# A change to a kernel

A Trainium2 kernel in raw Bass. Each change is traced through the code before it is run; then its result is given, and at the end why.

## The inputs

From the reference program:

~~~python
D_MODEL = 2048
BATCH = 1
SEQ = 512
DEPTH = 2
DEC_BATCH = 1
DEC_SEQ = 32
PAST_LEN = 256
CHUNK = 64
N_MIXERS = 2
N_HEADS = 16
HEAD_DIM = D_MODEL // N_HEADS
N_ATTN = (DEPTH + 1) // 2
N_HGRN = DEPTH // 2
Q_BLOCK = 128
SUB_CHUNK = 16
N_PROJ = 4
EPS = 1e-6
LB_FLOOR = 1e-30
kernel_name = 'stickbreak_hgrn2_streaming_step'
_drawn_inputs = setup_inputs
def setup_inputs(seed: int = 0) -> dict:
    key = jax.random.key(seed)
    ks = jax.random.split(key, 13)
    nrm = jax.random.normal
    scale = D_MODEL ** -0.5
    return {
        'x_prompt': nrm(ks[0], (BATCH, SEQ, D_MODEL), jnp.float32),
        'x_sample': nrm(ks[1], (DEC_BATCH, DEC_SEQ, D_MODEL), jnp.float32),
        'cache_k': nrm(ks[2], (N_ATTN, DEC_BATCH, PAST_LEN, N_HEADS, HEAD_DIM), jnp.float32),
        'cache_v': nrm(ks[3], (N_ATTN, DEC_BATCH, PAST_LEN, N_HEADS, HEAD_DIM), jnp.float32),
        'state_hgrn': 0.5 * nrm(ks[4], (N_HGRN, DEC_BATCH, N_HEADS, HEAD_DIM, HEAD_DIM), jnp.float32),
        'norm_w': 1.0 + 0.02 * nrm(ks[5], (DEPTH, D_MODEL), jnp.float32),
        'w_in': scale * nrm(ks[6], (DEPTH, D_MODEL, N_PROJ * D_MODEL), jnp.float32),
        'w_out': scale * nrm(ks[7], (DEPTH, D_MODEL, D_MODEL), jnp.float32),
        'q_norm_w': 1.0 + 0.02 * nrm(ks[8], (N_ATTN, HEAD_DIM), jnp.float32),
        'k_norm_w': 1.0 + 0.02 * nrm(ks[9], (N_ATTN, HEAD_DIM), jnp.float32),
        'hgrn_norm_w': 1.0 + 0.02 * nrm(ks[10], (N_HGRN, HEAD_DIM), jnp.float32),
        'hgrn_lb': 0.5 * nrm(ks[11], (N_HGRN, D_MODEL), jnp.float32),
    }
def setup_inputs(seed=0):
    import zlib
    import numpy as np
    out = dict(_drawn_inputs(seed))
    spreads = {}
    factors = {'state_hgrn': 3.916, 'q_norm_w': 22.056, 'hgrn_norm_w': 5.002}
    for name, (base, spread) in spreads.items():
        noise = np.random.default_rng([zlib.crc32(name.encode()), seed]).standard_normal(out[name].shape)
        drawn = base * np.exp(spread * noise) if base else spread * noise
        out[name] = __import__('jax').numpy.asarray(drawn.astype(out[name].dtype))
    for name, factor in factors.items():
        out[name] = (out[name] * factor).astype(out[name].dtype)
    return out
~~~

## The kernel

This version passes the check below. Parts that the changes do not touch are left out, as marked.

~~~python
from contextlib import ExitStack
import concourse.bass as bass
from concourse import mybir
F32 = mybir.dt.float32
F32R = mybir.dt.float32r
BF16 = mybir.dt.bfloat16
I32 = mybir.dt.int32
ALU = mybir.AluOpType
ACT = mybir.ActivationFunctionType
P = 128
D = 2048
KT = D // P
H = 16
SEQ, SAMPLE, PAST = 512, 32, 256
T = SEQ + SAMPLE
HT = T // 2
NB = SEQ // P
LAST = T - P
SROW = P - SAMPLE
# ... lines 20 to 29 left out
IN_HALVES = H * HEAD_HALVES
# ... lines 31 to 33 left out
LAYER_TILES = LAYER_HALVES // 2
Z_COL = [0, 512, 896, 1152]
Z_LEN = [512, 384, 256, 128]
Z_PAST0, Z_PAST1, Z_NEW = 1280, 1312, 1344
# ... lines 38 to 44 stand in the diff
               5: [], 6: []}]
LAST_FILL = [{-1: range(0, 4), 0: [], 1: [4, 5, 6], 2: [7, 8], 3: [9, 10], 4: [11, 12], 5: [13], 6: [14]},
             {-1: range(0, 3), 0: [3, 4], 1: [5, 6], 2: [7, 8], 3: [9], 4: [10, 11], 5: [12], 6: [13, 14]}]
class Chain:
    def __init__(self, eng, sem):
        self.eng, self.sem, self.base, self.n = eng, sem, 0, 0
    def done(self, ins):
        ins.then_inc(self.sem, 1)
        self.n += 1
        return self.n
    def wait(self, mark=None):
        self.eng.wait_ge(self.sem, self.base + (self.n if mark is None else mark))
    def enter(self, i, first, per):
        self.outer, self.first, self.per = self.base + self.n, first, per
        self.base, self.n = i * per + self.outer, 0
# ... lines 60 to 62 left out
def encoder_step(nc, x_prompt, x_sample, cache_k, cache_v, state_hgrn, norm_w, w_in, w_out, q_norm_w, k_norm_w,
# ... lines 64 to 66 left out
    with ExitStack() as ctx:
        def sb(name, shape, dt=F32):
            return ctx.enter_context(nc.sbuf_tensor(name, shape, dt))
        def sem(name):
            return ctx.enter_context(nc.semaphore(name))
# ... lines 72 to 77 left out
        Y = sb("Y", [P, 4, T])
        rstd_x = sb("rstd_x", [P, T])
        ident = sb("ident", [P, P])
# ... lines 81 to 83 left out
        ones_r = sb("ones_r", [P, P], F32R)
        ones = ones_r[:].bitcast(F32)
        hide = sb("hide", [P, P], BF16)
        hide_last = sb("hide_last", [P, SAMPLE], BF16)
# ... lines 88 to 95 left out
        work = ctx.enter_context(nc.sbuf_tensor("work", [P, WORK], F32))
        def work_r(name, at, n):
            return nc.alloc_sbuf_tensor_at(name, [P, n], F32R, offset=work_at + 4 * at)[:]
        psum = ctx.enter_context(nc.psum_tensor("psum", [P, 8, 512], F32))
        acc = [psum[:, 0:2, 0:HT], psum[:, 2:4, 0:HT]]
        M = [psum[:, 4 + i, :] for i in range(4)]
# ... lines 102 to 127 left out
        sp_hi = work_r("sp_hi", c.at, Z_ALL)
        sp_lo = work_r("sp_lo", c.at + Z_ALL, Z_ALL)
        qk_hi = work_r("qk_hi", c.at, 2 * T).rearrange("p (b t) -> p b t", b=2)
        qk_lo = work_r("qk_lo", c.at + 2 * T, 2 * T).rearrange("p (b t) -> p b t", b=2)
        v_hi, v_lo = [work_r(n, c.at + 2 * Z_ALL + i * 3 * P, 3 * P).rearrange("p (b d) -> p b d", b=3)
# ... lines 133 to 136 left out
        lse = c(T)
        cum = c(T)
        qs, kk, qe, kd = c(T), c(T), c(T), c(T)
        eb = c(T)
        gate_r = g_tmp_r = c(T)
        dl = [c(T) for _ in range(2)]
        xl = [c(T) for _ in range(2)]
        A = c(SEQ + SAMPLE)
        v_nat_r = c(5 * P).rearrange("p (b d) -> p b d", b=5)
        kd_nat = c(5 * P).rearrange("p (b d) -> p b d", b=5)
# ... lines 147 to 152 stand in the diff
        x_sq = c(T)
        sq_sum = c(T)
        y_nat = [c(5 * P).rearrange("p (b d) -> p b d", b=5) for _ in range(2)]
        x_more = [work[:, c.at - 2 * T + i * T:c.at - T + i * T] for i in range(2)]
        x_tmp = [c(T) for _ in range(2)]
        x_sq_b = c(T)
        x_nat_s = c(D)[0:SAMPLE]
# ... lines 160 to 162 left out
        ones_f = c(P)
        x_in = x_old + x_new + x_more
        XB = len(x_in)
# ... lines 166 to 172 stand in the diff
        hi_ready = sem("hi_ready"); lo_ready = sem("lo_ready"); half_done = sem("half_done")
        evacuated = sem("evacuated")
        vecs_turned = sem("vecs_turned"); vecs_ready = sem("vecs_ready")
        x_turned = sem("x_turned"); x_copied = sem("x_copied"); x_scaled = sem("x_scaled")
        x_squared = sem("x_squared"); x_summed = sem("x_summed"); x_stored = [sem("x_stored0"), sem("x_stored1")]
        x_old_loaded = [sem("x_old_loaded0"), sem("x_old_loaded1")]
# ... lines 179 to 183 left out
        qk_normed = sem("qk_normed"); stage_b = sem("att_scores"); k_copied = sem("k_copied")
# ... lines 185 to 191 left out
        r_sig = sem("r_sig"); r_kexp = sem("r_kexp"); r_qk = sem("r_qk"); r_eb = sem("r_eb")
        r_kdx = sem("r_kdx"); r_kde = sem("r_kde"); r_kd = sem("r_kd")
        r_vT = sem("r_v_turned"); r_v = sem("r_v_copied"); r_kdT = sem("r_kd_turned"); r_kdn = sem("r_kd_copied")
        r_diff = sem("r_diff"); r_dexp = sem("r_dexp"); r_x = sem("r_x"); r_lev = sem("r_level_scores")
        r_put = sem("r_scores_put")
        r_diag_put = sem("r_diag_put")
        r_upd = sem("r_update"); r_state = sem("r_state")
        r_gls = sem("r_gate_ls"); r_glog = sem("r_gate_log"); r_gsig = sem("r_gate_sig"); r_gate = sem("r_gate")
        r_out = sem("r_out"); r_ocp = sem("r_out_copied"); r_ohi = sem("r_out_sq_hi"); r_olo = sem("r_out_sq_lo"); r_ssq = sem("r_out_sum"); r_orstd = sem("r_out_rstd")
        s_loaded = sem("s_loaded"); s_stored = sem("s_stored")
        y_turned = sem("y_turned"); y_copied = sem("y_copied"); y_stored = [sem("y_stored0"), sem("y_stored1")]
        NL = len(LEVELS)
        def added(l, n):
            return n + (l * LAYER_TILES + 4 * H + 1)
# ... lines 206 to 216 left out
        def _(sp_eng):
            xp = x_prompt[0].rearrange("(b p) c -> p b c", p=P)
            def half(g, slot, src):
                if not (isinstance(g, int) and g < RING):
                    sp_eng.wait_ge(lo_ready, g - RING + 1)
                sp_eng.dma_start(w_raw[:, slot], src).then_inc(raw_loaded[slot], 16)
# ... lines 223 to 227 left out
            def load_x(q):
                cols = slice(X_CHUNKS[q] * P, X_CHUNKS[q + 1] * P)
                sp_eng.dma_start(x_nat[:, :, cols], xp[:, :, cols]).then_inc(x_loaded[q], 16)
            sp_eng.dma_start(vec_rows[0:32, :], norm_w.rearrange("l (k p) -> (l k) p", p=P)).then_inc(vec_loaded, 16)
            sp_eng.dma_start(vec_rows[32:48, :], hgrn_lb.rearrange("l (k p) -> (l k) p", p=P)).then_inc(vec_loaded, 16)
            sp_eng.dma_start(vec_rows[48:49, :], q_norm_w).then_inc(vec_loaded, 16)
            sp_eng.dma_start(vec_rows[49:50, :], k_norm_w).then_inc(vec_loaded, 16)
            sp_eng.dma_start(vec_rows[50:51, :], hgrn_norm_w).then_inc(vec_loaded, 16)
            load_x(0)
            sp_eng.dma_start(x_nat_s, x_sample[0]).then_inc(x_s_loaded, 16)
# ... lines 238 to 240 left out
            sp_eng.wait_ge(x_copied, 1)
            load_x(3)
            sp_eng.wait_ge(x_copied, 3)
            first_half(2)
            load_x(4)
            sp_eng.wait_ge(x_copied, 5)
            first_half(3)
            for l in range(2):
                for u in range(4 if l == 0 else 0, HEAD_HALVES):
                    in_half(l, 0, u)
                with sp_eng.Fori(1, H) as h:
# ... lines 252 to 254 left out
                def out_pair(i, first, last):
                    for u in range(4):
                        half(i * 4 + (out0 + u), u, w_out_v[l][u // 2][:, :, bass.ds(i * (2 * P) + (u % 2) * P, P)])
                    for par in range(2):
                        if first:
                            if par == 0:
                                sp_eng.wait_ge(qk_normed if l == 0 else r_qk, H)
                            if par == 0:
                                for b, stored in enumerate((x_in_stored, x_stored)[l]):
                                    sp_eng.wait_ge(stored, stored_all(l, b))
                        else:
                            sp_eng.wait_ge(evacuated, added(l, i * 2 + (par - 2)))
                        sp_eng.dma_start(x_old[par], x_residual[bass.ds(i * 2 + par, 1)].rearrange("a p t -> (a p) t")
                                         ).then_inc(x_old_loaded[par], 16)
                out_pair(0, True, False)
                with sp_eng.Fori(1, KT // 2) as i:
                    out_pair(i, False, False)
            sp_eng.wait_ge(v_stored, 32 * H)
            sp_eng.wait_ge(k_stored, 32 * H)
            sp_eng.wait_ge(s_stored, 32 * H)
            for par in range(2):
                sp_eng.wait_ge(y_stored[par], 32 * (KT // 2))
                sp_eng.wait_ge(x_stored[par], 16 * (KT // 2))
        @block.gpsimd
        def _(pool):
            ch = Chain(pool, pool_chain)
            ch.done(pool.memset(ident[:], 0.0))
            ch.wait()
            pool.affine_select(out=ident[:], in_=ident[:], pattern=[[-1, P]], base=0, channel_multiplier=1,
                               compare_op=ALU.not_equal, fill=1.0).then_inc(ident_ready, 1)
# ... lines 285 to 293 left out
            ch.wait()
# ... lines 295 to 299 left out
            ch.done(pool.affine_select(out=hide_last[:], in_=hide_last[:], pattern=[[0, SAMPLE]], base=-SROW,
                                       channel_multiplier=1, compare_op=ALU.is_ge, fill=MASKED))
            ch.wait()
            ch.done(pool.affine_select(out=hide_last[:], in_=hide_last[:], pattern=[[1, SAMPLE]], base=SROW,
                                       channel_multiplier=-1, compare_op=ALU.is_gt, fill=MASKED))
            for m in LEVELS:
# ... lines 306 to 308 left out
                ch.wait()
                ch.done(pool.affine_select(out=v, in_=v, pattern=[[2 * m, 64 // m], [0, m]], base=m - 1,
                                           channel_multiplier=-1, compare_op=ALU.is_ge, fill=0.0))
                ch.wait()
            pool.wait_ge(ident_ready, 1)
            ch.done(pool.tensor_copy(neg_tri[:], tri_f))
            ch.done(pool.tensor_copy(neg_ones[:], neg_f))
            ch.done(pool.tensor_copy(ones_r[:], ones_f))
            pool.tensor_copy(ident_b[:], ident[:]).then_inc(consts_ready, 1)
            def add_squares(n, squares):
# ... lines 319 to 321 left out
                pool.tensor_tensor(sq_sum, sq_sum, squares, ALU.add).then_inc(x_summed, 1)
            for n in range(KT):
                add_squares(n, (x_sq, x_sq_b)[n % 2])
            pool.wait_ge(o_ready, H)
            pool.memset(sq_sum, 0.0).then_inc(pool_chain, 1)
            ch.n += 1
            ch.wait()
# ... lines 329 to 331 left out
        def _(pe):
# ... lines 333 to 353 left out
            def att_sums_and_turns(h):
                pe.wait_ge(qk_lo_ready, h + 1)
# ... lines 356 to 371 left out
            def att_scores(h):
                pe.wait_ge(qkn_lo_ready, h + 1)
# ... lines 374 to 381 left out
                for b in range(2):
                    pe.matmul(M[2][:, 384 + b * SAMPLE:384 + (b + 1) * SAMPLE], past_kT[:, b * P:(b + 1) * P],
                              qn[:, SEQ:T], start=False, stop=True, skip_group_check=True)
                pe.matmul(M[2][:, 448:480], kn[:, LAST:T], qn[:, SEQ:T], start=False, stop=False,
# ... lines 386 to 389 left out
                for b in range(NB):
                    mm = turn(M[3][:, b * P:(b + 1) * P], kn[:, b * P:(b + 1) * P])
                mm.then_inc(stage_b, 1)
            def att_cumulated(h):
                pe.wait_ge(sp_ready, h + 1)
                pe.wait_ge(k_copied, h + 1)
                turn(M[3][:, 0:P], kn[:, LAST:T])
# ... lines 397 to 400 left out
                for part_ in (sp_hi, sp_lo):
                    for b in range(NB):
                        for later in range(b + 1, NB):
# ... lines 404 to 411 left out
            def att_mixed(h):
# ... lines 413 to 415 left out
                pe.wait_ge(v_lo_ready, h + 1)
# ... lines 417 to 422 left out
                out = M[1][:, 384:384 + SAMPLE]
                pe.matmul(out, past_v[:, 0, :], za[:, Z_PAST0:Z_PAST0 + SAMPLE], start=True, stop=False)
                pe.matmul(out, past_v[:, 1, :], za[:, Z_PAST1:Z_PAST1 + SAMPLE], start=False, stop=False)
                pe.matmul(out, v_nat[:, 4, :], za[:, Z_NEW:Z_NEW + SAMPLE], start=False, stop=True).then_inc(stage_d, 1)
            def rec_turn_v(h):
# ... lines 428 to 430 left out
                for b in range(NB):
                    turn(M[3][:, b * P:(b + 1) * P], Y[:, 2, b * P:(b + 1) * P])
                turn(M[2][:, 0:P], Y[:, 2, LAST:T]).then_inc(r_vT, 1)
            def rec_level(h, i, bank):
                m = LEVELS[i]
                pe.wait_ge(r_x, h * NL + (i + 1))
                x = xl[i % 2]
                for b in range(NB):
                    rhs = x[:, b * P:(b + 1) * P].rearrange("p (b j) -> p b j", j=2 * m)[:, :, m:2 * m]
                    mm = pe.matmul(M[bank][:, b * 64:(b + 1) * 64], x[:, b * P:(b + 1) * P], rhs,
                                   start=True, stop=True)
                if m <= SAMPLE // 2:
                    rhs = x[:, SEQ:T].rearrange("p (b j) -> p b j", j=2 * m)[:, :, m:2 * m]
                    mm = pe.matmul(M[bank][:, 256:256 + SAMPLE // 2], x[:, LAST:T], rhs, start=True, stop=True)
# ... lines 445 to 458 stand in the diff
                    pe.wait_ge(r_kd, h + 1)
                    for b in range(NB):
                        turn(M[3][:, b * P:(b + 1) * P], kd[:, b * P:(b + 1) * P])
                    pe.wait_ge(r_diag_put, h + 1)
                    turn(M[2][:, 0:P], kd[:, LAST:T]).then_inc(r_kdT, 1)
                    rec_level(h, 1, 0)
                elif u == 2:
                    pe.wait_ge(r_kdn, h + 1)
                    for b in range(NB):
                        pe.matmul(M[3][:, b * P:(b + 1) * P], kd_nat[:, b, :], v_nat_r[:, b, :], start=True, stop=True)
                    pe.matmul(M[2][:, 0:P], kd_nat[SROW:P, 4, :], v_nat_r[SROW:P, 4, :], start=True, stop=True
                              ).then_inc(r_upd, 1)
                    pe.wait_ge(r_put, h * NL + 1)
                    rec_level(h, 2, 1)
                elif u == 3:
                    pe.wait_ge(r_put, h * NL + 2)
                    rec_level(h, 3, 0)
                    pe.wait_ge(r_put, h * NL + 3)
                    rec_level(h, 4, 1)
# ... lines 478 to 487 stand in the diff
                        pe.matmul(out, v_nat_r[:, b, :], A[:, b * P:(b + 1) * P], start=True, stop=(b == 0))
                        if b:
                            pe.matmul(out, S[:, b, :], qe[:, b * P:(b + 1) * P], start=False, stop=True)
# ... lines 491 to 496 stand in the diff
                    pe.matmul(M[0], ones_r[:], o_lo[:, 0:SEQ], start=False, stop=True)
                    pe.matmul(M[1][:, 0:SAMPLE], ones_r[:], o_hi[:, SEQ:T], start=True, stop=False)
                    pe.matmul(M[1][:, 0:SAMPLE], ones_r[:], o_lo[:, SEQ:T], start=False, stop=True).then_inc(r_ssq, 1)
# ... lines 500 to 514 left out
            pe.wait_ge(ident_ready, 1)
            pe.wait_ge(vec_loaded, 16 * 5)
            turn(M[0][:, 0:51], vec_rows, n=51).then_inc(vecs_turned, 1)
            def start_turn(k):
# ... lines 519 to 526 left out
                for b in range(NB):
# ... lines 528 to 530 left out
                turn(psum[:, at + 1, 0:SAMPLE], x_nat_s[:, k * P:(k + 1) * P], n=SAMPLE).then_inc(x_turned, 1)
# ... lines 532 to 543 left out
            def rms_sum(l):
                pe.wait_ge(x_summed, (l + 1) * KT)
                pe.matmul(M[0], ones, sq_sum[:, 0:SEQ], start=True, stop=True)
                pe.matmul(M[1][:, 0:SAMPLE], ones, sq_sum[:, SEQ:T], start=True, stop=True).then_inc(rms_summed, 1)
            for l in range(2):
# ... lines 549 to 558 left out
                with pe.Fori(0, H - 1) as h:
# ... lines 560 to 582 left out
                def turn_y(n, par):
# ... lines 584 to 588 left out
                    turn(M[1][:, 0:P], x_new[par][:, LAST:T]).then_inc(y_turned, 1)
# ... lines 590 to 595 left out
        def _(act):
            ch = Chain(act, act_chain)
            nc.scalar.preload_act_table_set("natural_log_exp_and_others")
            def func(out, in_, f, **kw):
                return nc.scalar.activation(out, in_, f, **kw)
            def hi(g, slot):
# ... lines 602 to 604 left out
                func(w_hi[:, slot], w_raw[:, slot], ACT.Copy).then_inc(hi_ready, 1)
# ... lines 606 to 612 left out
            def act_split(ks):
                for k in ks:
                    func(act_hi[:, k, :], full[:, k, :], ACT.Copy).then_inc(act_hi_ready, 1)
            def att_square(h):
                act.wait_ge(evacuated, h * 4 + 2)
                if not (isinstance(h, int) and h == 0):
                    act.wait_ge(qk_normed, h)
                func(qk_sq, Y[:, 0:2, :], ACT.Square).then_inc(qk_squared, 1)
                func(qk_hi, Y[:, 0:2, :], ACT.Square).then_inc(qk_hi_ready, 1)
# ... lines 622 to 625 left out
            def att_act(h, u):
                if u == 0:
# ... lines 628 to 631 left out
                    func(past_kT, M[2][:, 192:448], ACT.Copy).then_inc(past_copied, 1)
                    ch.wait()
# ... lines 634 to 636 left out
                    ch.wait()
                    ch.done(func(g_tmp, g_tmp, ACT.Exp, scale=-1.0))
                    act.wait_ge(qk_normed, h + 1)
                    func(qk_hi, qkn, ACT.Copy).then_inc(qkn_hi_ready, 1)
                    ch.wait()
                    func(g_tmp, g_tmp, ACT.Ln, bias=one_c[:]).then_inc(gate_log, 1)
                elif u == 1:
# ... lines 644 to 648 left out
                    func(v_hi, v_nat[:, 0:3, :], ACT.Copy).then_inc(v_hi_ready, 1)
                elif u == 2:
# ... lines 651 to 656 left out
                    func(k_nat[:, 0:NB, :], M[3].rearrange("p (b d) -> p b d", b=NB), ACT.Copy).then_inc(k_copied, 1)
                    ch.wait()
                    ch.done(func(za, za, ACT.Exp, scale=-1.0))
                    ch.wait()
                    func(za, za, ACT.Ln, bias=one_c[:]).then_inc(soft_log, 1)
                elif u == 3:
                    act.wait_ge(v_copied, h + 1)
                    act.dma_start(v_prompt_v[:, :, bass.ds(h, 1), :].rearrange("p b h d -> p b (h d)"), v_nat[:, 0:NB, :]).then_inc(v_stored, 16)
                    act.dma_start(v_sample[0, 0][:, bass.ds(h, 1), :].rearrange("p h d -> p (h d)"), v_nat[SROW:P, 4, :]).then_inc(v_stored, 16)
                    act.wait_ge(soft, h + 1)
                    func(sp_hi, za, ACT.Copy).then_inc(sp_hi_ready, 1)
                elif u == 5:
# ... lines 669 to 671 left out
                    func(za[:, 896:Z_ALL], M[2][:, 0:480], ACT.Exp).then_inc(w_att, 1)
                    ch.wait()
                    act.wait_ge(w_att, h + 1)
                    func(sp_hi, za, ACT.Copy).then_inc(att_hi_ready, 1)
                    func(k_nat[:, 4, :], M[3][:, 0:P], ACT.Copy).then_inc(k_last_copied, 1)
                elif u == 6:
                    act.wait_ge(k_copied, h + 1)
                    act.wait_ge(k_last_copied, h + 1)
                    act.dma_start(k_prompt_v[:, :, bass.ds(h, 1), :].rearrange("p b h d -> p b (h d)"), k_nat[:, 0:NB, :]).then_inc(k_stored, 16)
                    act.dma_start(k_sample[0, 0][:, bass.ds(h, 1), :].rearrange("p h d -> p (h d)"), k_nat[SROW:P, 4, :]).then_inc(k_stored, 16)
# ... lines 682 to 689 left out
            def rec_next(h, u):
                if u == 5:
                    act.wait_ge(evacuated, h * 4 + (LAYER_TILES + 2))
                    ch.done(func(r_tmp, Y[:, 0:2, :], ACT.Abs))
                    ch.wait()
                    ch.done(func(r_tmp, r_tmp, ACT.Exp, scale=-1.0))
                    ch.wait()
                    func(r_tmp, r_tmp, ACT.Ln, bias=one_c[:]).then_inc(r_log, 1)
                elif u == 6:
                    act.wait_ge(r_ls, h + 1)
                    ch.done(func(lse, r_tmp[:, 1], ACT.Abs, bias=LOG_BA[:, bass.ds(h, 1)]))
                    ch.wait()
                    ch.done(func(lse, lse, ACT.Exp, scale=-1.0))
                    ch.wait()
                    func(lse, lse, ACT.Ln, bias=one_c[:]).then_inc(r_lse, 1)
                    func(r_tmp[:, 0], r_tmp[:, 0], ACT.Exp).then_inc(r_sig, 1)
                    act.wait_ge(r_kx, h + 1)
                    func(kk, kk, ACT.Exp).then_inc(r_kexp, 1)
            def level_exp(h, i):
                n = T if LEVELS[i] <= SAMPLE // 2 else SEQ
                act.wait_ge(r_diff, h * NL + (i + 1))
                func(dl[i % 2][:, 0:n], dl[i % 2][:, 0:n], ACT.Exp).then_inc(r_dexp, 1)
            def rec_act(h, u):
                if u == 0:
                    act.wait_ge(r_vT, h + 1)
                    ch.done(func(v_nat_r[:, 0:NB, :], M[3].rearrange("p (b d) -> p b d", b=NB), ACT.Copy))
                    func(v_nat_r[:, 4, :], M[2][:, 0:P], ACT.Copy).then_inc(r_v, 1)
                elif u == 1:
                    act.wait_ge(evacuated, h * 4 + (LAYER_TILES + 4))
                    ch.done(func(g_tmp_r, Y[:, 3, :], ACT.Abs))
                    ch.wait()
                    ch.done(func(g_tmp_r, g_tmp_r, ACT.Exp, scale=-1.0))
                    ch.wait()
                    func(g_tmp_r, g_tmp_r, ACT.Ln, bias=one_c[:]).then_inc(r_glog, 1)
                    level_exp(h, 2)
                elif u == 2:
                    act.wait_ge(r_kdT, h + 1)
                    ch.done(func(kd_nat[:, 0:NB, :], M[3].rearrange("p (b d) -> p b d", b=NB), ACT.Copy))
                    func(kd_nat[:, 4, :], M[2][:, 0:P], ACT.Copy).then_inc(r_kdn, 1)
                    level_exp(h, 3)
                    act.wait_ge(r_gls, h + 1)
                    func(g_tmp_r, g_tmp_r, ACT.Exp).then_inc(r_gsig, 1)
                elif u == 3:
                    level_exp(h, 4)
# ... lines 734 to 747 stand in the diff
                level_exp(h, 0)
                act.wait_ge(r_kdx, h + 1)
                func(kd, kd, ACT.Exp).then_inc(r_kde, 1)
# ... lines 751 to 756 stand in the diff
                ch.done(func(o_sq[:, 0:SEQ], M[0], ACT.Ln, scale=1.0 / P, bias=eps[:]))
                ch.done(func(o_sq[:, SEQ:T], M[1][:, 0:SAMPLE], ACT.Ln, scale=1.0 / P, bias=eps[:]))
                ch.wait()
# ... lines 760 to 764 left out
            for k in range(KT + 1):
                if k < KT:
# ... lines 767 to 771 left out
                    func(x_in[k % XB][:, 0:SEQ], psum[:, 6 - 2 * (k % 2), :], ACT.Copy).then_inc(x_copied, 1)
                if k:
                    act.wait_ge(x_scaled, k)
                    func(act_hi[:, k - 1, :], x_tmp[(k - 1) % 2], ACT.Copy).then_inc(act_hi_ready, 1)
                if k in START_SPLITS:
                    g = START_SPLITS.index(k)
# ... lines 778 to 790 left out
            def rms(l):
# ... lines 792 to 797 left out
                ch.done(func(rstd_x[:, SEQ:T], M[1][:, 0:SAMPLE], ACT.Ln, scale=1.0 / D, bias=eps[:]))
                ch.wait()
                func(rstd_x[:], rstd_x[:], ACT.Exp, scale=-0.5).then_inc(rstd_ready, 1)
            for l in range(2):
# ... lines 802 to 815 left out
                        att_square(0)
                    elif l == 1 and u >= 5:
                        rec_next(0, u)
# ... lines 819 to 825 stand in the diff
                            att_act(h, u)
                            att_next(h + 1, u)
                        else:
# ... lines 829 to 835 left out
                    ch.leave(H - 1)
                g0 = l * LAYER_HALVES + IN_HALVES
                for u in range(-1, 7):
                    if u == -1:
                        act.wait_ge(half_done, g0)
                        act.wait_ge(o_ready, l * H + H - 1)
                    else:
                        (att_act if l == 0 else rec_act)(H - 1, u)
# ... lines 844 to 850 left out
                if l == 1:
                    rec_norm(H - 1)
                act.wait_ge(o_ready, (l + 1) * H)
# ... lines 854 to 862 left out
                def out_tile(i, par, last):
# ... lines 864 to 869 left out
                    func(full[:, bass.ds(n, 1), :].rearrange("p a t -> p (a t)"), x_new[par], ACT.Copy,
# ... lines 871 to 875 left out
                def put_y(i, par):
# ... lines 877 to 880 left out
                    ch.done(func(y_nat[par][:, 0:NB, :], M[0].rearrange("p (b d) -> p b d", b=NB), ACT.Copy))
                    func(y_nat[par][:, 4, :], M[1][:, 0:P], ACT.Copy).then_inc(y_copied, 1)
                    ch.wait()
                    act.wait_ge(y_copied, n + 1)
                    act.dma_start(y_prompt_v[:, :, bass.ds(n * P, P)], y_nat[par][:, 0:NB, :]).then_inc(y_stored[par], 16)
                    act.dma_start(y_sample[0][:, bass.ds(n * P, P)], y_nat[par][SROW:P, 4, :]).then_inc(y_stored[par], 16)
# ... lines 887 to 899 left out
        def _(dve):
# ... lines 901 to 912 left out
            def evacuate(l, h, j):
                dve.wait_ge(half_done, h * HEAD_HALVES + (l * LAYER_HALVES + 2 * j + 2))
                if l == 0 and j < 2 and not (isinstance(h, int) and h == 0):
                    dve.wait_ge(qk_normed, h)
                dve.tensor_tensor(Y[:, j, :].rearrange("p (a t) -> p a t", a=2), acc[j % 2],
                                  rstd_x[:].rearrange("p (a t) -> p a t", a=2), ALU.mult).then_inc(evacuated, 1)
            def att_dve(h, u):
                if u == 0:
# ... lines 921 to 930 left out
                    dve.scalar_tensor_tensor(out=kn, in0=Y[:, 1, :], scalar=WK, in1=qk_sq[:, 1, :],
                                             op0=ALU.mult, op1=ALU.mult).then_inc(qk_normed, 1)
                elif u == 1:
                    dve.wait_ge(qkn_hi_ready, h + 1)
                    dve.wait_ge(qk_normed, h + 1)
                    dve.tensor_tensor(qk_lo, qkn, qk_hi.bitcast(F32), ALU.subtract).then_inc(qkn_lo_ready, 1)
                    dve.wait_ge(gate_log, h + 1)
                    dve.scalar_tensor_tensor(out=g_tmp, in0=Y[:, 3, :], scalar=0.0, in1=g_tmp,
                                             op0=ALU.min, op1=ALU.subtract).then_inc(gate_ls, 1)
                elif u == 2:
                    dve.wait_ge(gate_sig, h + 1)
                    dve.tensor_tensor(gate, Y[:, 3, :], g_tmp, ALU.mult).then_inc(gate_ready, 1)
                    dve.wait_ge(v_hi_ready, h + 1)
                    dve.wait_ge(v_copied, h + 1)
                    dve.tensor_tensor(v_lo, v_nat[:, 0:3, :], v_hi.bitcast(F32), ALU.subtract).then_inc(v_lo_ready, 1)
                elif u == 3:
                    dve.wait_ge(soft_log, h + 1)
                    for k, (at, src) in enumerate(((0, M[0]), (512, M[1][:, 0:384]), (896, M[2][:, 0:480]))):
# ... lines 949 to 951 left out
                        ins.then_inc(soft, 1) if k == 2 else ch.done(ins)
                elif u == 4:
                    dve.wait_ge(sp_hi_ready, h + 1)
                    dve.tensor_tensor(sp_lo, za, sp_hi.bitcast(F32), ALU.subtract).then_inc(sp_ready, 1)
                elif u == 6:
                    dve.wait_ge(w_att, h + 1)
                    dve.wait_ge(att_hi_ready, h + 1)
                    dve.tensor_tensor(sp_lo, za, sp_hi.bitcast(F32), ALU.subtract).then_inc(weights_ready, 1)
                elif u == 7:
# ... lines 961 to 964 left out
                    dve.tensor_tensor(full[:, bass.ds(h, 1), SEQ:T].rearrange("p a t -> p (a t)"),
                                      M[1][:, 384:384 + SAMPLE], gate[:, SEQ:T], ALU.mult).then_inc(o_ready, 1)
            def att_next(h, u):
                if u == 7:
                    dve.wait_ge(qk_hi_ready, h + 1)
                    dve.tensor_tensor(qk_lo, qk_sq, qk_hi.bitcast(F32), ALU.subtract).then_inc(qk_lo_ready, 1)
            def rec_log_sigmoids(h):
                dve.wait_ge(r_log, h + 1)
                dve.scalar_tensor_tensor(out=r_tmp, in0=Y[:, 0:2, :], scalar=0.0, in1=r_tmp,
                                         op0=ALU.min, op1=ALU.subtract).then_inc(r_ls, 1)
            def rec_next(h, u):
                if u == 6:
                    if not (isinstance(h, int) and h == 0):
                        dve.wait_ge(r_lev, h * NL)
                    dve.wait_ge(r_ls, h + 1)
                    dve.tensor_tensor(kk, r_tmp[:, 1], Y[:, 1, :], ALU.subtract).then_inc(r_kx, 1)
                    dve.wait_ge(r_lse, h + 1)
                    ch.done(dve.tensor_scalar(cum, r_tmp[:, 1], LOG_BA[:, bass.ds(h, 1)], 0.0, ALU.add, ALU.max))
                    ch.wait()
                    ch.done(dve.tensor_tensor(cum, cum, lse, ALU.add))
                    ch.wait()
                    ch.done(dve.tensor_scalar(lse, cum, LOG_A[:, bass.ds(h, 1)], 0.0, ALU.add, ALU.min))
                    dve.wait_ge(r_sig, h + 1)
                    ch.done(dve.tensor_tensor(qs, Y[:, 0, :], r_tmp[:, 0], ALU.mult))
                    ch.wait()
                    dve.tensor_tensor_scan(cum, run_on[:], lse, 0.0, ALU.mult, ALU.add).then_inc(r_cum, 1)
                elif u == 7:
                    dve.wait_ge(r_kexp, h + 1)
                    dve.tensor_scalar(kk, kk, ONE_LB[:, bass.ds(h, 1)], None, ALU.mult).then_inc(r_qk, 1)
            def level(h, i, part):
                m = LEVELS[i]
                n = T if m <= SAMPLE // 2 else SEQ
# ... lines 997 to 999 left out
                d1, d2 = cut(dl[i % 2])
                c1, c2 = cut(cum)
                x1, x2 = cut(xl[i % 2])
                r = cum[:, 0:n].rearrange("p (b j) -> p b j", j=2 * m)[:, :, m - 1:m].broadcast_to([P, n // (2 * m), m])
                if part == 0:
                    if i >= 2:
                        dve.wait_ge(r_x, h * NL + (i - 1))
                    ch.done(dve.tensor_tensor(d1, r, c1, ALU.subtract))
                    dve.tensor_tensor(d2, c2, r, ALU.subtract).then_inc(r_diff, 1)
                else:
                    dve.wait_ge(r_dexp, h * NL + (i + 1))
                    if i >= 2:
                        dve.wait_ge(r_lev, h * NL + (i - 1))
                    ch.done(dve.tensor_tensor(x1, cut(kk)[0], d1, ALU.mult))
                    dve.tensor_tensor(x2, cut(qs)[1], d2, ALU.mult).then_inc(r_x, 1)
            def put(h, i, bank):
                m = LEVELS[i]
                dve.wait_ge(consts_ready, 1)
                if i:
                    dve.wait_ge(r_put, h * NL + i)
                dve.wait_ge(r_lev, h * NL + (i + 1))
                msk = level_mask[:, MASK_COL[m]:MASK_COL[m] + 64].bitcast(I32).rearrange("p (b j) -> p b j", j=m)
                for b in range(NB):
                    dst = A[:, b * P:(b + 1) * P].rearrange("p (b j) -> p b j", j=2 * m)[:, :, m:2 * m]
                    src = M[bank][:, b * 64:(b + 1) * 64].rearrange("p (b j) -> p b j", j=m)
                    ins = dve.copy_predicated(dst, msk, src)
                    if b < NB - 1 or m <= SAMPLE // 2:
                        ch.done(ins)
                if m <= SAMPLE // 2:
                    dst = A[:, SEQ:T].rearrange("p (b j) -> p b j", j=2 * m)[:, :, m:2 * m]
                    src = M[bank][:, 256:256 + SAMPLE // 2].rearrange("p (b j) -> p b j", j=m)
                    nb = SAMPLE // 2 // m
                    ins = dve.copy_predicated(dst, msk[:, 64 // m - nb:64 // m, :], src)
                ins.then_inc(r_put, 1)
# ... lines 1034 to 1039 stand in the diff
                    ins = dve.tensor_tensor(kd[:, b * P:b * P + n], v[:, n - 1:n].broadcast_to([P, n]), v, ALU.subtract)
                    ins.then_inc(r_kdx, 1) if b == NB else ch.done(ins)
                level(h, 1, 0)
            def rec_dve(h, u):
                if u == 0:
                    dve.wait_ge(r_qk, h + 1)
                    if not (isinstance(h, int) and h == 0):
                        dve.wait_ge(o_ready, h + H)
                    level(h, 0, 1)
# ... lines 1049 to 1065 stand in the diff
                    put(h, 0, 1)
                    level(h, 2, 1)
                    level(h, 3, 0)
                elif u == 2:
                    put(h, 1, 0)
                    level(h, 3, 1)
                    level(h, 4, 0)
                elif u == 3:
                    put(h, 2, 1)
# ... lines 1075 to 1081 left out
                    ch.done(dve.scalar_tensor_tensor(out=S[:, 5, :], in0=S[:, 0, :], scalar=eb[:, T - 1:T],
                                                     in1=M[2][:, 0:P], op0=ALU.mult, op1=ALU.add))
                    for b in range(1, NB):
                        ch.wait()
                        ins = dve.scalar_tensor_tensor(out=S[:, b + 1, :], in0=S[:, b, :],
                                                       scalar=eb[:, (b + 1) * P - 1:(b + 1) * P],
                                                       in1=M[3][:, b * P:(b + 1) * P], op0=ALU.mult, op1=ALU.add)
                        ins.then_inc(r_state, 1) if b == NB - 1 else ch.done(ins)
                elif u == 4:
                    put(h, 3, 0)
                    level(h, 5, 1)
# ... lines 1093 to 1107 stand in the diff
                ch.done(dve.scalar_tensor_tensor(out=o_cp, in0=o_cp, scalar=WO, in1=o_sq, op0=ALU.mult, op1=ALU.mult))
                ch.wait()
                dve.tensor_tensor(full[:, bass.ds(h, 1), :].rearrange("p a t -> p (a t)"), o_cp, gate_r, ALU.mult
                                  ).then_inc(o_ready, 1)
            dve.wait_ge(vecs_turned, 1)
            ch.done(dve.tensor_copy(vecs[:], M[0][:, 0:51]))
            ch.wait()
            ch.done(dve.tensor_scalar(WQS, WQ, float(P) ** -0.5, None, ALU.mult))
            dve.tensor_tensor(LB_T, LB_RAW, LB_RAW, ALU.subtract).then_inc(vecs_ready, 1)
            for k in range(KT + 1):
                if k < KT:
# ... lines 1119 to 1123 left out
                    dve.tensor_copy(x_in[k % XB][:, SEQ:T], psum[:, 7 - 2 * (k % 2), 0:SAMPLE]).then_inc(x_s_copied, 1)
# ... lines 1125 to 1128 left out
                    dve.tensor_scalar(x_tmp[k % 2], x_in[k % XB], NORM[0][:, k:k + 1], None, ALU.mult
                                      ).then_inc(x_scaled, 1)
                if k:
                    dve.wait_ge(act_hi_ready, k)
                    dve.wait_ge(x_scaled, k)
                    dve.tensor_tensor(act_lo[:, k - 1, :], x_tmp[(k - 1) % 2], act_hi[:, k - 1, :].bitcast(F32),
                                      ALU.subtract).then_inc(act_lo_ready, 1)
                if k in START_SPLITS:
                    g = START_SPLITS.index(k)
                    lo(g, g % RING)
            for j in range(2):
                dve.wait_ge(half_done, 3 + j)
                dve.tensor_copy(Y[:, j, :].rearrange("p (a t) -> p a t", a=2), acc[j]).then_inc(evacuated, 1)
# ... lines 1142 to 1144 left out
            ch.wait()
            ch.done(dve.tensor_tensor(LB_T, LB_E, LB_R, ALU.mult))
            ch.wait()
            ch.done(dve.tensor_tensor(LB, LB_T, LB_T, ALU.subtract))
            ch.wait()
            ch.done(dve.tensor_scalar(LB, LB, 0.0, LB_TOP, ALU.max, ALU.min))
            ch.wait()
            ch.done(dve.tensor_scalar(ONE_LB, LB, -1.0, 1.0, ALU.mult, ALU.add))
            ch.wait()
            dve.tensor_scalar(LB_R, LB, LB_FLOOR, TWO60, ALU.max, ALU.mult).then_inc(vecs_ready, 1)
            dve.wait_ge(act_chain, 3)
            ch.done(dve.tensor_scalar(LOG_A, LOG_A, -LN_TWO60, None, ALU.add))
            ch.wait()
            ch.done(dve.tensor_tensor(LOG_BA, LOG_BA, LOG_A, ALU.subtract))
# ... lines 1159 to 1164 stand in the diff
                    dve.tensor_tensor(Y[:, 0:2, :], Y[:, 0:2, :], rstd_x[:].unsqueeze(1).broadcast_to([P, 2, T]),
                                      ALU.mult).then_inc(first_scaled, 1)
                for u in range(0 if l else 4, HEAD_HALVES):
                    split_ahead(l, 0, u)
# ... lines 1169 to 1172 left out
                    if l == 1 and u == 6:
                        rec_log_sigmoids(0)
                    (att_next if l == 0 else rec_next)(0, u)
# ... lines 1176 to 1184 stand in the diff
                            evacuate(l, h + 1, u // 2 - 1)
                        if l == 0:
                            att_dve(h, u)
# ... lines 1188 to 1194 left out
                                rec_gate(h)
                                rec_distances(h + 1)
                    ch.leave(H - 1)
# ... lines 1198 to 1203 stand in the diff
                        act_split((2 * l + 1) * KT, LAST_SPLIT[l][u])
                    if u == 1:
                        lo(g0 + 3, 3)
# ... lines 1207 to 1210 left out
                if l == 1:
                    rec_gate(H - 1)
                act_split((2 * l + 1) * KT, [KT - 1])
                def out_pair(l, i, first=False, last=False):
                    for par in range(2):
# ... lines 1216 to 1228 left out
                        dve.tensor_tensor(x_new[par].rearrange("p (a t) -> p a t", a=2), acc[par],
                                          x_old[par].rearrange("p (a t) -> p a t", a=2), ALU.add).then_inc(evacuated, 1)
# ... lines 1231 to 1236 left out
_OUTS = [(1, SEQ, D), (1, SAMPLE, D), (1, 1, SEQ, H, P), (1, 1, SEQ, H, P), (1, 1, H, P, P),
         (1, 1, SAMPLE, H, P), (1, 1, SAMPLE, H, P), (1, 1, H, P, P)]
# ... lines 1239 to 1253 left out
~~~

## The check

Each version is built for the chip and then run in the instruction-level simulator with its race detector on. The run must end, and the outputs must be finite and agree with the reference within bounds. A version can fail by a data race, a semaphore race, a deadlock, NaN or inf, wrong values, a read of memory that it has not written, or a refusal by the build. The simulator fills memory that was never written with NaN and refuses most reads of bytes that still belong to an earlier tile.

## Change 1, to the kernel above

~~~diff
--- before.py
+++ after.py
@@ -38,7 +38,7 @@
 Z_ALL = 1376
 LEVELS = [64, 32, 16, 8, 4, 2, 1]
 MASK_COL = {m: 64 * i for i, m in enumerate(LEVELS)}
-START_SPLITS = [1, 2, 8, 10, 14, 16]
+START_SPLITS = [1, 2, 6, 8, 14, 16]
 X_CHUNKS = [0, 2, 4, 8, 12, KT]
 LAST_SPLIT = [{-1: range(0, 4), 0: [], 1: range(4, 12), 2: [], 3: [], 4: range(12, 15), 5: [], 6: []},
               {-1: range(0, 3), 0: range(3, 6), 1: range(6, 8), 2: range(8, 10), 3: range(10, 12), 4: range(12, 15),
@@ -147,6 +147,12 @@
         S = c(6 * P).rearrange("p (b d) -> p b d", b=6)
         o_cp, o_sq = xl
         o_hi, o_lo = [work_r(n, (4 * 2 + 2 + i) * T, T) for i, n in enumerate(("o_hi", "o_lo"))]
+        own = lse
+        own_hi = work_r("own_hi", 0, T)
+        own_lo = work_r("own_lo", T, T)
+        pair = dl[0][:, 0:HT]
+        pair_hi = work_r("pair_hi", (4 * 2 + 3) * T, HT)
+        pair_lo = work_r("pair_lo", (4 * 2 + 3) * T + HT, HT)
         c = Carve()
         x_old = [c(T) for _ in range(2)]
         x_new = [c(T) for _ in range(2)]
@@ -166,7 +172,7 @@
         x_nat = full[:, :, :].rearrange("p a b -> p (a b)")[:, 0:NB * D].rearrange("p (b c) -> p b c", b=NB)
         x_loaded = [sem(f"x_loaded{i}") for i in range(len(X_CHUNKS) - 1)]; x_s_loaded = sem("x_s_loaded"); x_s_copied = sem("x_s_copied")
         x_in_stored = [sem(f"x_in_stored{i}") for i in range(XB)]
-        ident_ready = sem("ident_ready"); start_sq = sem("start_sq"); r_diag = sem("r_diag"); soft = sem("softplus"); sp_hi_ready = sem("sp_hi_ready"); qk_hi_ready = sem("qk_hi_ready"); qk_lo_ready = sem("qk_lo_ready"); qkn_hi_ready = sem("qkn_hi_ready"); qkn_lo_ready = sem("qkn_lo_ready"); v_hi_ready = sem("v_hi_ready"); v_lo_ready = sem("v_lo_ready"); w_att = sem("att_weights"); att_hi_ready = sem("att_weights_hi"); vec_loaded = sem("vec_loaded")
+        ident_ready = sem("ident_ready"); start_sq = sem("start_sq"); r_diag = sem("r_own_scores"); r_prod = sem("r_own_products"); r_phi = sem("r_own_hi"); r_plo = sem("r_own_lo"); r_pprod = sem("r_pair_products"); r_pphi = sem("r_pair_hi"); r_pplo = sem("r_pair_lo"); r_osum = sem("r_out_summed"); soft = sem("softplus"); sp_hi_ready = sem("sp_hi_ready"); qk_hi_ready = sem("qk_hi_ready"); qk_lo_ready = sem("qk_lo_ready"); qkn_hi_ready = sem("qkn_hi_ready"); qkn_lo_ready = sem("qkn_lo_ready"); v_hi_ready = sem("v_hi_ready"); v_lo_ready = sem("v_lo_ready"); w_att = sem("att_weights"); att_hi_ready = sem("att_weights_hi"); vec_loaded = sem("vec_loaded")
         consts_ready = sem("consts_ready"); pool_chain = sem("pool_chain")
         act_chain = sem("act_chain"); dve_chain = sem("dve_chain")
         raw_loaded = [sem(f"raw_loaded{i}") for i in range(RING)]
@@ -445,14 +451,14 @@
                 mm.then_inc(r_lev, 1)
             def rec_stage(h, u):
                 if u == 0:
-                    pe.wait_ge(r_qk, h + 1)
+                    pe.wait_ge(r_plo, h + 1)
                     if not (isinstance(h, int) and h == 0):
                         pe.wait_ge(r_orstd, h)
-                    for b in range(NB):
-                        pe.matmul(M[0][:, b * P:(b + 1) * P], kk[:, b * P:(b + 1) * P], qs[:, b * P:(b + 1) * P],
-                                  start=True, stop=True)
                     pe.wait_ge(r_v, h + 1)
-                    pe.matmul(M[2][:, P:P + SAMPLE], kk[:, LAST:T], qs[:, SEQ:T], start=True, stop=True
+                    pe.matmul(M[0], ones_r[:], own_hi[:, 0:SEQ], start=True, stop=False)
+                    pe.matmul(M[0], ones_r[:], own_lo[:, 0:SEQ], start=False, stop=True)
+                    pe.matmul(M[2][:, P:P + SAMPLE], ones_r[:], own_hi[:, SEQ:T], start=True, stop=False)
+                    pe.matmul(M[2][:, P:P + SAMPLE], ones_r[:], own_lo[:, SEQ:T], start=False, stop=True
                               ).then_inc(r_diag, 1)
                     rec_level(h, 0, 1)
                 elif u == 1:
@@ -478,10 +484,8 @@
                 elif u == 4:
                     pe.wait_ge(r_put, h * NL + 4)
                     rec_level(h, 5, 0)
-                    pe.wait_ge(r_put, h * NL + 5)
-                    rec_level(h, 6, 1)
                 elif u == 5:
-                    pe.wait_ge(r_put, h * NL + 7)
+                    pe.wait_ge(r_put, h * NL + (NL - 1))
                     pe.wait_ge(r_state, h + 1)
                     for b in range(NB):
                         out = M[3][:, b * P:(b + 1) * P]
@@ -491,6 +495,9 @@
                     out = M[2][:, 0:SAMPLE]
                     pe.matmul(out, v_nat_r[:, 4, :], A[:, SEQ:T], start=True, stop=False)
                     pe.matmul(out, S[:, 0, :], qe[:, SEQ:T], start=False, stop=True).then_inc(r_out, 1)
+                    pe.wait_ge(r_pplo, h + 1)
+                    pe.matmul(M[1][:, 0:HT], ones_r[:], pair_hi, start=True, stop=False)
+                    pe.matmul(M[1][:, 0:HT], ones_r[:], pair_lo, start=False, stop=True).then_inc(r_lev, 1)
                 elif u == 6:
                     pe.wait_ge(r_olo, h + 1)
                     pe.matmul(M[0], ones_r[:], o_hi[:, 0:SEQ], start=True, stop=False)
@@ -734,14 +741,13 @@
                     level_exp(h, 5)
                 elif u == 4:
                     level_exp(h, 6)
+                    act.wait_ge(r_pprod, h + 1)
+                    func(pair_hi, pair, ACT.Copy).then_inc(r_pphi, 1)
                     act.wait_ge(r_state, h + 1)
                     act.dma_start(s_prompt[0, 0][bass.ds(h, 1)].rearrange("h a b -> (h a) b"), S[:, NB, :]).then_inc(s_stored, 16)
                     act.dma_start(s_sample[0, 0][bass.ds(h, 1)].rearrange("h a b -> (h a) b"), S[:, 5, :]).then_inc(s_stored, 16)
                 elif u == 6:
-                    act.wait_ge(r_out, h + 1)
-                    ch.done(func(o_cp[:, 0:SEQ], M[3], ACT.Copy))
-                    ch.done(func(o_cp[:, SEQ:T], M[2][:, 0:SAMPLE], ACT.Copy))
-                    ch.wait()
+                    act.wait_ge(r_osum, h + 1)
                     func(o_sq, o_cp, ACT.Square).then_inc(r_ocp, 1)
                     func(o_hi, o_cp, ACT.Square).then_inc(r_ohi, 1)
             def rec_decays(h):
@@ -751,6 +757,8 @@
                 level_exp(h, 1)
                 act.wait_ge(r_cum, h + 1)
                 func(eb, cum, ACT.Exp).then_inc(r_eb, 1)
+                act.wait_ge(r_prod, h + 1)
+                func(own_hi, own, ACT.Copy).then_inc(r_phi, 1)
             def rec_norm(h):
                 act.wait_ge(r_ssq, h + 1)
                 act.wait_ge(r_olo, h + 1)
@@ -819,7 +827,7 @@
                 if l == 1:
                     rec_decays(0)
                 with act.Fori(0, H - 1) as h:
-                    ch.enter(h, 0, 10 if l == 0 else 12)
+                    ch.enter(h, 0, 10)
                     for u in range(HEAD_HALVES):
                         split_ahead(l, h + 1, u)
                         if l == 0:
@@ -1034,6 +1042,8 @@
             def rec_distances(h):
                 dve.wait_ge(r_cum, h + 1)
                 level(h, 0, 0)
+                dve.wait_ge(r_qk, h + 1)
+                dve.tensor_tensor(own, qs, kk, ALU.mult).then_inc(r_prod, 1)
                 for b in range(5):
                     n = P if b < NB else SAMPLE
                     v = cum[:, b * P:b * P + n]
@@ -1049,17 +1059,19 @@
                     dve.wait_ge(r_kde, h + 1)
                     dve.tensor_tensor(kd, kd, kk, ALU.mult).then_inc(r_kd, 1)
                     level(h, 1, 1)
+                    dve.wait_ge(r_phi, h + 1)
+                    dve.wait_ge(r_prod, h + 1)
+                    dve.tensor_tensor(own_lo, own, own_hi.bitcast(F32), ALU.subtract).then_inc(r_plo, 1)
                     dve.wait_ge(r_eb, h + 1)
                     ch.done(dve.tensor_tensor(qe, qs, eb, ALU.mult))
                 elif u == 1:
                     dve.wait_ge(r_diag, h + 1)
-                    ch.done(dve.tensor_tensor(A[:, 0:SEQ].rearrange("p (b t) -> p b t", b=NB),
-                                              M[0].rearrange("p (b t) -> p b t", b=NB),
-                                              ident[:].unsqueeze(1).broadcast_to([P, NB, P]), ALU.mult))
-                    dve.tensor_tensor(A[:, SEQ:T], M[2][:, P:P + SAMPLE], ident[:, SROW:P], ALU.mult
+                    dve.wait_ge(r_phi, h + 1)
+                    dve.wait_ge(r_plo, h + 1)
+                    ch.done(dve.tensor_tensor(own[:, 0:SEQ], M[0], Y[:, 2, 0:SEQ], ALU.mult))
+                    dve.tensor_tensor(own[:, SEQ:T], M[2][:, P:P + SAMPLE], Y[:, 2, SEQ:T], ALU.mult
                                       ).then_inc(r_diag_put, 1)
                     level(h, 2, 0)
-                    dve.wait_ge(r_diag_put, h + 1)
                     dve.wait_ge(r_glog, h + 1)
                     dve.scalar_tensor_tensor(out=g_tmp_r, in0=Y[:, 3, :], scalar=0.0, in1=g_tmp_r,
                                              op0=ALU.min, op1=ALU.subtract).then_inc(r_gls, 1)
@@ -1093,15 +1105,29 @@
                     level(h, 6, 0)
                     put(h, 4, 1)
                     level(h, 6, 1)
+                    dve.wait_ge(r_x, h * NL + NL)
+                    dve.tensor_tensor(pair, xl[0][:, 0:T:2], xl[0][:, 1:T:2], ALU.mult).then_inc(r_pprod, 1)
                     dve.wait_ge(r_gsig, h + 1)
                     dve.tensor_tensor(gate_r, Y[:, 3, :], g_tmp_r, ALU.mult).then_inc(r_gate, 1)
                 elif u == 5:
                     put(h, 5, 0)
-                    put(h, 6, 1)
+                    dve.wait_ge(r_pphi, h + 1)
+                    dve.tensor_tensor(pair_lo, pair, pair_hi.bitcast(F32), ALU.subtract).then_inc(r_pplo, 1)
                 elif u == 6:
                     dve.wait_ge(r_ocp, h + 1)
                     dve.wait_ge(r_ohi, h + 1)
                     dve.tensor_tensor(o_lo, o_sq, o_hi.bitcast(F32), ALU.subtract).then_inc(r_olo, 1)
+            def rec_output(h):
+                dve.wait_ge(r_lev, h * NL + NL)
+                dve.wait_ge(r_diag_put, h + 1)
+                dve.wait_ge(r_pplo, h + 1)
+                dve.wait_ge(r_put, h * NL + (NL - 1))
+                dve.tensor_tensor(pair, M[1][:, 0:HT], Y[:, 2, 0:T:2], ALU.mult).then_inc(r_put, 1)
+                dve.wait_ge(r_put, h * NL + NL)
+                ch.done(dve.tensor_tensor(own[:, 1:T:2], own[:, 1:T:2], pair, ALU.add))
+                ch.wait()
+                ch.done(dve.tensor_tensor(o_cp[:, 0:SEQ], M[3], own[:, 0:SEQ], ALU.add))
+                dve.tensor_tensor(o_cp[:, SEQ:T], M[2][:, 0:SAMPLE], own[:, SEQ:T], ALU.add).then_inc(r_osum, 1)
             def rec_gate(h):
                 dve.wait_ge(r_orstd, h + 1)
                 dve.wait_ge(r_gate, h + 1)
@@ -1159,6 +1185,8 @@
             for l in range(2):
                 if l == 1:
                     act_split(2 * KT)
+                    ch.done(dve.memset(A, 0.0))
+                    ch.wait()
                 if l == 0:
                     dve.wait_ge(rstd_ready, 1)
                     dve.wait_ge(evacuated, 2)
@@ -1176,9 +1204,11 @@
                 if l == 1:
                     rec_distances(0)
                 with dve.Fori(0, H - 1) as h:
-                    ch.enter(h, 0, 5 if l == 0 else 55)
+                    ch.enter(h, 0, 5 if l == 0 else 53)
                     for u in range(HEAD_HALVES):
                         split_ahead(l, h + 1, u)
+                        if l == 1 and u == 6:
+                            rec_output(h)
                         if u == 0:
                             evacuate(l, h, 3)
                         elif u % 2 == 0:
@@ -1198,6 +1228,8 @@
                 evacuate(l, H - 1, 3)
                 g0 = l * LAYER_HALVES + IN_HALVES
                 for u in range(-1, 8):
+                    if l == 1 and u == 6:
+                        rec_output(H - 1)
                     if u >= 0:
                         (att_dve if l == 0 else rec_dve)(H - 1, u)
                     if u < 7:
~~~

### Trace

1. Hunks in order.
 - `START_SPLITS` moves splits 2 and 3 from k=8, 10 to k=6, 8.
 - New aliases: `own = lse`, `own_hi`/`own_lo` at work offsets 0 and T, `pair = dl[0][:, 0:HT]`, `pair_hi`/`pair_lo` at 11T and 11T+HT.
 - Eight semaphore names are added or renamed around `r_diag`.
 - PE u=0: the diagonal blocks become ones-matmuls over `own_hi`/`own_lo` into M[0] and M[2][:, 128:160].
 - PE u=4 loses level 6. PE u=5 waits for `NL - 1` puts and adds the pair matmul into M[1], which increments `r_lev`.
 - ACT u=4 makes `pair_hi`; u=6 loses two copies; `rec_decays` makes `own_hi`; chain stride 12 to 10.
 - DVE: `own` product, `own_lo`, own times V, `pair`, `pair_lo`, new `rec_output`, one memset of A, stride 55 to 53.

2. Splits. SP issues `first_half(2)` after `x_copied` 3 and `first_half(3)` after 5. ACT has issued seven copies before its split at k=6 and nine before k=8. DVE runs its splits at the same k. Slots 2 and 3 look like first uses of a four-slot ring (`lo(g0 + 3, 3)`). No wait cycle appears.

3. Where do the aliases land? The existing `o_hi` formula is (8+2)T = 10T, and the carve after `lse` puts `dl[0]` at 10T if `lse` is at 2T. So `r_tmp` is 0 to 2T, `dl[1]` is 11T, and `xl` is 12T and 13T. The first carve lines are left out, but the offsets fit. `own_hi`/`own_lo` lie on `r_tmp`; `pair_hi`/`pair_lo` fill `dl[1]` exactly.

4. Is `r_tmp` free for `own_hi`? Its last readers for a head are the `cum`, `kk` and `qs` operations on DVE and `lse` on ACT. DVE issues `own` later with `r_prod`, and ACT waits for it. `own_lo` waits for `r_phi`, after ACT's own reads. The next overwrite is ACT's Abs at u=5. ACT waited for `r_kdT` at u=2, which PE raises after its diagonal matmuls. Both directions are ordered.

5. Is `lse` free for `own`? The scan that reads it raises `r_cum`, which `rec_distances` waits for. `own` lives until `rec_output`. ACT rewrites `lse` in `rec_next(h+1, 6)`; `rec_act(h, 6)` waits for `r_osum`, raised by the last reader. The loop lines that place `rec_act` before `rec_next` are left out; the attention pair is printed in that order. The Trainium skill's PSUM page calls the VectorE queue strict FIFO, and `d1`/`d2` under `r_diff` already depend on one final increment.

6. Could `dve.wait_ge(r_qk, h + 1)` in `rec_distances` wait on its own engine's future? Before the loop, `rec_next(0, 7)` precedes `rec_distances(0)`. In the loop, `rec_distances(h + 1)` follows `rec_gate(h)` at the end of the body, while the `rec_next` call is in left-out lines. Nothing printed puts it after the distances. ACT supplies `r_kexp` at its u=6, so `r_qk` arrives.

7. PSUM at u=0 and 1. M[0] was last read by the norm, and PE waits for `r_orstd`, h. M[2] follows `r_v`. Each two-matmul group starts with `start=True`, and the M[0] and M[2] groups are in different banks. DVE reads both after `r_diag`. PE rewrites M[2] and M[0] only after `r_diag_put`. Each DVE product has one PSUM input. Closed.

8. Level 6 by hand, m=1: `x1` is k at even columns times exp(0), and `x2` is q at odd columns times its decay. `xl[0][:, 0:T:2]` and `[:, 1:T:2]` have 272 columns each, equal to HT. The ones-sum gives the score of (2i, 2i+1), then multiplies V at 2i and adds at 2i+1. That is the removed entry. The own term is q·k summed over partitions times V at t, the former diagonal. V in `Y[:, 2]` has head dimension on partitions, as the output does. Values match.

9. Pair hazards. `xl[0]` is complete after `r_x` 7. `pair` overwrites `dl[0]` after DVE's level-6 reads. `pair_hi` overwrites `dl[1]` after `r_pprod`, behind the level-5 product. `pair_lo` waits for `r_pphi`. PE waits for `r_pplo` and for `r_put` h*7+6; put 4 had freed M[1] at 5. `rec_output` waits for `r_lev` h*7+7, so M[1], M[2] and M[3] are complete. The later `o_hi` and `o_lo` writes follow `r_osum` and `r_ocp`, behind PE's pair reads.

10. Semaphore totals. `r_lev`: six levels plus the pair, 7. `r_put`: puts 0 to 5 plus `rec_output`, 7. `r_x`: 7. Head 1 therefore starts at 7, head 15 at 105, as `h * NL` expects. ACT chain: two `ch.done` leave, 12 to 10. DVE chain: put 6 had four done copies, `rec_output` adds two, 55-4+2 = 53. Both agree.

11. A. Formerly the diagonal product rewrote all of A per head. Now one memset precedes layer 1, and predicated copies rewrite the same masked positions each head. Diagonal and level-6 entries remain zero, also the sample block's rows 0 to 95. A is at 14T = 7616 to 8160. The memset comes earlier than the old first write. The layer-0 names at that offset depend on left-out carves. `x_nat_s` there is a start-only buffer, consumed long before. A race with an attention store would need `k_nat` or `v_nat` there; no printed line places them so.

12. `Y[:, 2]` now lives until `rec_output`. `evacuate(l, h + 1, 2)` is at DVE u=6, and `rec_output(h)` stands before it, with a wait on its V-reading instruction. The tail calls it at u=6 too.

13. Deadlock walk at u=5 and 6. PE stage 5 needs `r_put` 6 and `r_pplo`, both from DVE u=5, and `r_state`. `pair_lo` needs ACT u=4, whose `r_pprod` is from DVE u=4. DVE u=6 needs PE stage 5; ACT u=6 needs `r_osum`; DVE's `o_lo` then needs ACT; PE stage 6 needs `r_olo`. No cycle.

14. M[3] and M[2] after the output: DVE now reads them. The next V turn's waits are left out; the old reader was ACT's copy, released through `r_ocp` or later, and `r_ocp` now follows `r_osum`. Operand types repeat the `o_hi`/`o_lo` form, and PE widths 512, 272 and 32 fit one bank.

15. No fault is shown by the printed lines. The riskiest new accesses are the early memset of A and the long life of `own` in `lse`; the latter is closed by `act.wait_ge(r_osum, h + 1)`. The forecast is a pass, with the remaining risk in left-out carves and loop lines.

Verdict before the run: it passes the check (chance of passing: 82 in 100).

### Result

The version failed with a data race.

~~~text
RaceCondition: Single-core race (core 0)
WRITE(own_hi_57) without proper synchronization with prior op WRITE(work) that updates x_old_loaded0 to 144, but this WRITE only waited on x_old_loaded0 >= 128. The prior op is SDMA packets on HWDGE queue of SP (qSPDynamicHW) engines 0,1,2,3,4,5,6,7,8,9,10,11,12,13,14,15 (#319 on engine 0).
Prior Instruction I-341 :  SP DMACopy wait:S[x_stored1]>=128 out=[dt.float32@work_set:[[10208, 128], [1, 544]]] in=[dt.float32@x_residual_set:[[544, 128], [1, 544]]] queue=qSPDynamicHW mode=Copy oob_is_err=True cce_op=AluOpType.bypass single_packet=False ant_dge_precooked=True  update:S[x_old_loaded0]+=16
Current Instruction I-4497 : ACT Activation wait:S[r_own_products]>=R[Activation_tmp_4443] out=[dt.float32r@own_hi_57_set:[[544, 128], [1, 544]]] in=[dt.float32@work_set+1088:[[10208, 128], [1, 544]], 0, 1, 0] func=ActivationFunctionType.Copy  update:S[r_own_hi]++1
~~~

## Trying a fix

The prior write, I-341, is SP's load of `x_old[0]` in layer 1. Layer 0 gives `x_old_loaded0` eight increments of 16, or 128, so 144 is the ninth load. The current write, I-4497, is ACT's `own_hi`, and the 128 it had waited for covers layer 0 only. `x_old` restarts the carve, so its tiles match `own_hi` at 0 and `own_lo` at T. `out_pair` releases both tiles at `r_qk` H, once the last use of `r_tmp`. The new aliases live longer: after `r_qk` come `own`, `own_hi`, `own_lo` and PE's four matmuls, for head 15 too. The load must wait for PE's last reads. `r_diag` H marks them, follows `r_plo` and `r_phi`, and, placed at par 0, also guards the second tile. Moving the aliases would need free space.

~~~diff
--- before.py
+++ after.py
@@ -265,5 +265,5 @@
                         if first:
                             if par == 0:
-                                sp_eng.wait_ge(qk_normed if l == 0 else r_qk, H)
+                                sp_eng.wait_ge(qk_normed if l == 0 else r_diag, H)
                             if par == 0:
                                 for b, stored in enumerate((x_in_stored, x_stored)[l]):
~~~

`r_diag` rises once a head, so H is its full count, and it comes after both writes and all PE reads of `own_hi` and `own_lo`. No cycle appears: SP has issued all input halves and the first four output halves before this wait, and head 15's `r_diag` needs none of the residual loads. No space or chain count changes. The remaining risk is a second hazard in the output phase or a value error that the race hid. Chance of passing: 87 in 100.

The patched version passed the check.

The run confirms that ordering the layer-1 residual loads behind `r_diag` removes the race and that no second fault fails the check; the patched version was not run on a chip. It cures the fault and keeps all of change 1. Those first two `x_old` loads now wait for head 15's own-score products and for PE's reads of `own_hi` and `own_lo`. The layer-0 gate on `qk_normed` is untouched.

## Why change 1 failed

The rule: a semaphore that frees bytes for a DMA has to be raised after the last access to them, in the last iteration too. It comes from the gate in `out_pair`, which opens both `x_old` slots once for the whole layer.

Before the change that gate held. `r_qk` reaching 16 came after head 15's reads of `r_tmp`, and nothing later in the head used those columns.

A chip would be exposed too (not run): a landing load can corrupt the scores, or ACT and DVE can overwrite the loaded residual.

The trace in hindsight. Step 4 went wrong with "The next overwrite is ACT's Abs at u=5" and "Both directions are ordered." It assumed that the only later user of `r_tmp`'s columns was the next head. Head 15 has no next Abs; the next writer is SP's `x_old` load.

The printed code showed this. Change 1's own context has `c = Carve()` and `x_old = [c(T) for _ in range(2)]` directly below the new aliases. The SP block prints the gate on `r_qk`, H, and step 6 itself examined the wait for `r_qk` in `rec_distances`, which stands just before the line that makes `own`.

Step 15 then named the long life of `own` as a riskiest access and placed the remaining risk in left-out lines, whereas the fault stands in printed ones. The patched version changes one of them.

To carry over. When a change places a new buffer on an old one's bytes and fills it later in the iteration, list every carve over those bytes, and check that each semaphore freeing them for the next phase, DMA loads included, is raised after the new last access of the last iteration.
